# A change to a kernel

A Trainium2 kernel in raw Bass. Each change is traced through the code before it is run; then its result is given, and at the end why.

## The inputs

From the reference program:

~~~python
D_MODEL = 1024
BATCH = 1
SEQ = 128
DEPTH = 4
DEC_BATCH = 1
DEC_SEQ = 256
PAST_LEN = 128
GRID_W = 64
N_MIXERS = 3
N_HEADS = 16
N_KV_HEADS = 4
HEAD_DIM = 64
Q_PER_KV = N_HEADS // N_KV_HEADS
QKV_DIM = (N_HEADS + 2 * N_KV_HEADS) * HEAD_DIM
WINDOW = 128
BLOCK = 128
ROPE_THETA = 10000.0
MLA_HEADS = 16
MLA_Q_LORA = 384
MLA_KV_LORA = 256
MLA_NOPE = 64
MLA_ROPE = 32
MLA_V = 64
N_EXPERTS = 16
N_GROUPS = 4
EXPERTS_PER_GROUP = N_EXPERTS // N_GROUPS
TOP_K = 2
D_EXPERT = 256
EPS = 1e-6
N_LAYERS_A = (DEPTH + 2) // 3
N_LAYERS_B = (DEPTH + 1) // 3
N_LAYERS_C = DEPTH // 3
kernel_name = 'hybrid_dit_prefix_denoise_step'
~~~

The reference program's inputs, by name, type and shape:

~~~text
x_prompt: float32 [1, 128, 1024]
x_sample: float32 [1, 256, 1024]
cache_swa_k: float32 [1, 2, 128, 4, 64]
cache_swa_v: float32 [1, 2, 128, 4, 64]
cache_qkn_k: float32 [1, 1, 128, 4, 64]
cache_qkn_v: float32 [1, 1, 128, 4, 64]
cache_mla_ckv: float32 [1, 1, 128, 256]
cache_mla_kpe: float32 [1, 1, 128, 32]
c: float32 [1, 1024]
c_ctx: float32 [1024]
w_mod: float32 [4, 1024, 6144]
b_mod: float32 [4, 6144]
norm_mix: float32 [4, 1024]
norm_ffn: float32 [4, 1024]
swa_wqkv: float32 [2, 1024, 1536]
swa_wo: float32 [2, 1024, 1024]
swa_sink: float32 [2, 16]
qkn_wqkv: float32 [1, 1024, 1536]
qkn_wo: float32 [1, 1024, 1024]
qkn_qnorm: float32 [1, 64]
qkn_knorm: float32 [1, 64]
mla_wdq: float32 [1, 1024, 384]
mla_qnorm: float32 [1, 384]
mla_wuq: float32 [1, 384, 1536]
mla_wdkv: float32 [1, 1024, 288]
mla_kvnorm: float32 [1, 256]
mla_wukv: float32 [1, 256, 2048]
mla_wo: float32 [1, 1024, 1024]
w_router: float32 [1024, 16]
router_bias: float32 [16]
moe_w_gate: float32 [4, 16, 1024, 256]
moe_w_up: float32 [4, 16, 1024, 256]
moe_w_down: float32 [4, 16, 256, 1024]
final_norm: float32 [1024]
~~~

## The kernel

This version passes the check below. Parts that the changes do not touch are left out, as marked.

~~~python
from contextlib import ExitStack
import numpy as np
import concourse.bass as bass
from concourse import mybir
F32 = mybir.dt.float32
U32 = mybir.dt.uint32
BF16 = mybir.dt.bfloat16
ALU = mybir.AluOpType
ACT = mybir.ActivationFunctionType
AX = mybir.AxisListType
P = 128
D = 1024
KC = D // P
DEPTH = 4
KINDS = [0, 1, 2, 0]
STACK = [0, 0, 0, 1]
NB = 3
COND = [0, 1, 1]
NT = NB * P
H, G, DH = 16, 4, 64
E, DE = 16, 256
# ... lines 22 to 24 left out
FIXED = 4
# ... lines 26 to 30 left out
BLOCKS = SLOTS // P
LATE = 2
STORED = BLOCKS - LATE
FURTHER = NT - NARROW
PASSES = -(-FURTHER // P)
STEPS = PASSES * E
SLOT_ROWS = SLOTS + E * FURTHER
VC = 704
QKV_ORDER = (4, 0, 1, 2, 3, 5)
ROPED = (5, 10, 12, 17)
# ... lines 41 to 46 stand in the diff
NEG = -2.0 ** 100
def host_constants():
# ... lines 49 to 59 left out
    out = dict(ident=np.eye(P), masks=masks.reshape(P, 2 * P), rope64=rope(64).reshape(P, 128),
# ... lines 61 to 64 left out
               beyond=np.concatenate([r + P * np.arange(PASSES)[None],
# ... lines 66 to 74 left out
    late = [("mod", L, v, q) for v in range(2, 6) for q in range(4)]
# ... lines 76 to 81 left out
    units, at = {"first": late[:first]}, first
    for key, n in counts:
# ... lines 84 to 111 left out
    begin, end, mark = {}, {}, {}
# ... lines 113 to 116 left out
        for key in units:
# ... lines 118 to 121 left out
    for L in range(DEPTH):
# ... lines 123 to 145 left out
        at = run_mods(mods["route"][:4], now + 52.0)
# ... lines 147 to 158 left out
    name, L = key[0], key[1]
# ... lines 160 to 163 left out
    name, (L, phase) = key[0], phase_of(key)
# ... lines 165 to 168 left out
        late = (13,) if last_block(key[2]) < BLOCKS - 3 else tuple(range(6)) + (8, 9, 10, 11) if key[2] >= E - FIXED else ()
# ... lines 170 to 180 left out
    L, part = phase
    if part == "moe":
        late = {13: "mixed_in", 8: "heads", 9: "heads", 12: "heads"}
# ... lines 184 to 190 left out
    begin, end, mark = unit_times()
    waiting = sorted(begin, key=lambda key: (begin[key], end[key]))
    place, order, fills, free_at, now = {}, [], [0] * SLOT_COUNT, [0.0] * SLOT_COUNT, 0.0
# ... lines 194 to 202 left out
        free = {home: max(max(free_at[s], home_opens(s, phase, mark)) for s in home) for home in homes(key)}
        best = min(free, key=free.get)
        at = max(free[best], opens(key))
# ... lines 206 to 215 left out
        for n, key in enumerate(waiting[:AHEAD]):
# ... lines 217 to 219 left out
        at, _, key, home = min(found)
# ... lines 221 to 226 left out
def plan_jobs():
    order = [("cond", "v"), ("gains", "v")]
    alt = "va"
    for L in range(DEPTH):
        part = "qkv" if KINDS[L] < 2 else "lat"
        for n, (what, at) in enumerate(opening(L)):
# ... lines 233 to 241 left out
        else:
            order += [(("qlT", L, c), "v") for c in range(3)] + [(("ckvT", L, c), "a") for c in range(2)]
            order += [(("kpeT", L), "v")]
# ... lines 245 to 251 stand in the diff
        for b in range(NB):
            order += [(("wo", L, u, b), "w") for u in range(3)]
# ... lines 254 to 263 left out
    for n, (key, eng) in enumerate(order):
# ... lines 265 to 268 left out
def build(nc, A):
    ring_place, ring_order = plan_ring()
    jobs, job_at = plan_jobs()
    ctx = ExitStack()
    with ctx:
        def sb(name, shape):
            return ctx.enter_context(nc.sbuf_tensor(name, shape, F32))
        def sem(name):
            return ctx.enter_context(nc.semaphore(name))
# ... lines 278 to 284 left out
        kT = sb("kT", [P, 4, 4 * P])
        gbc = sb("gbc", [P, 2, 2, D])
        kc = sb("kc", [P, 4, 2, DH])
        ident = sb("ident", [P, P])
# ... lines 289 to 314 left out
        before = sb("before", [P, P])
# ... lines 316 to 326 left out
        beyond = sb("beyond", [P, 2 * PASSES])
# ... lines 328 to 330 left out
        id_of = ctx.enter_context(nc.sbuf_tensor("id_of", [P, BLOCKS], U32))
# ... lines 332 to 335 left out
        row_of = ctx.enter_context(nc.sbuf_tensor("row_of", [P, 2, NB], U32))
        beyond_of = ctx.enter_context(nc.sbuf_tensor("beyond_of", [P, 2, NB], U32))
        wk_early = sb("wk_early", [P, 2, NB])
# ... lines 339 to 344 stand in the diff
        ov_f = sb("ov_f", [P, 4])
        ov_idx = ctx.enter_context(nc.sbuf_tensor("ov_idx", [P, 2], U32))
        m_all = nc.dram_tensor("m_all", [DEPTH * 6, 4, 32, UC], F32).ap()
        h_rows = nc.dram_tensor("h_rows", [NT, D], F32).ap()
        ids = nc.dram_tensor("ids", [SLOT_ROWS, 1], U32).ap()
        y_slots = nc.dram_tensor("y_slots", [STORED * P, D], F32).ap()
        y_beyond = nc.dram_tensor("y_beyond", [E * FURTHER, D], F32).ap()
        qkv = work[:, 0:NB * 1536].rearrange("p (b n) -> p b n", b=NB)
        qT = work[:, NB * 1536:].rearrange("p (k n) -> p k n", k=8)
# ... lines 354 to 360 left out
        late = [xn[:, k, 0:NB * LATE * P].rearrange("p (b n) -> p b n", b=NB) for k in range(2)]
        lateT = hT[:, :, :].rearrange("p a n -> p (a n)")[:, 2 * D:2 * D + NB * LATE * P].rearrange(
            "p (i n) -> p i n", n=P)
        COMB = [(0, 1), (2, 3), (4, 5)]
        xg = hT[:, :, :].rearrange("p a n -> p (a n)")[:, 0:2 * D].rearrange("p (s n) -> p s n", s=2)
        ys = kT[:, :, :].rearrange("p a n -> p (a n)").rearrange("p (s n) -> p s n", s=2)
        ql = xn[:, 0:2, :].rearrange("p a n -> p (a n)")[:, 0:NB * MLA_Q].rearrange("p (b n) -> p b n", b=NB)
        qlT = hT[:, 0:3, :]
        ckvT = hT[:, 3:6, :].rearrange("p a n -> p (a n)")[:, 0:1024].rearrange("p (c n) -> p c n", c=2)
# ... lines 370 to 375 left out
        kpe = squares[:, 2560:2944].rearrange("p (b n) -> p b n", b=4)
# ... lines 377 to 391 left out
        bank = [ctx.enter_context(nc.psum_tensor(f"bank{i}", [P, 512], F32)) for i in range(8)]
        slot_full = [sem(f"slot_full{s}") for s in range(SLOT_COUNT)]
        slot_used = [sem(f"slot_used{s}") for s in range(SLOT_COUNT)]
        bank_full, freed_v, freed_a = sem("bank_full"), sem("freed_v"), sem("freed_a")
        const_in, cond_in, x_in, xs_in, cache_in, cols_ready, out_done = (sem(s) for s in
            ("const_in", "cond_in", "x_in", "xs_in", "cache_in", "cols_ready", "out_done"))
        gate_in = [sem("gate_in0"), sem("gate_in1")]
        first_in, second_in = [sem(f"first_in{b}") for b in range(NB)], [sem(f"second_in{b}") for b in range(NB)]
        mod_stored, mod_copied, mod_cols_in = [sem("mod_stored0"), sem("mod_stored1")], sem("mod_copied"), sem("mod_cols_in")
        v_chain, a_chain, p_chain = sem("v_chain"), sem("a_chain"), sem("p_chain")
        raw_silu, raw_ready, mod_ready, mod_full = (sem(s) for s in
            ("raw_silu", "raw_ready", "mod_ready", "mod_full"))
        sumsq, rstd_ready, xn_ready, wo_mul, x_mixed, x_moe_v = (sem(s) for s in
            ("sumsq", "rstd_ready", "xn_ready", "wo_mul", "x_mixed", "x_moe_v"))
        head_sq, head_ms, head_rstd, roped_v, qk_ready = (sem(s) for s in
            ("head_sq", "head_ms", "head_rstd", "roped_v", "qk_ready"))
        max_ready, probs, pt_full, pt_a, pt_v, o_full, o_ready, esink_done, rden_ready, r_full, r_copied = (sem(s) for s in
            ("max_ready", "probs", "pt_full", "pt_a", "pt_v", "o_full", "o_ready", "esink_done", "rden_ready", "r_full",
             "r_copied"))
        lat_sq, lat_rstd, states, wr_ready, first_ready, masks_ready = (sem(s) for s in
            ("lat_sq", "lat_rstd", "states", "wr_ready", "first_ready", "masks_ready"))
        freed = {"v": freed_v, "a": freed_a, "p": probs, "w": wo_mul}
        (gates_ready, au_full, sil_full, act_full, acT_full, acT_ready, y_full, y_lo, y_hi, ys_free) = (sem(s) for s in
            ("gates_ready", "au_full", "sil_full", "act_full", "acT_full", "acT_ready", "y_full", "y_lo", "y_hi",
             "ys_free"))
        rows_ready, wk_ready, over_ready, h_out, xT_full, xT_a, xT_v, ids_zeroed, ids_out, held_ready = (sem(s) for s in
            ("rows_ready", "wk_ready", "over_ready", "h_out", "xT_full", "xT_a", "xT_v",
             "ids_zeroed", "ids_out", "held_ready"))
# ... lines 420 to 426 stand in the diff
            ("ov_idx_ready", "ov_g_in", "ov_xT_full", "ov_xT_ready", "ov_w_in",
             "ov_au_full", "ov_sil", "ov_act", "ov_acT_full", "ov_acT_ready", "ov_y_full", "ov_y", "ov_y_out"))
        ov_chain, ov_done, ov_issued, ov_picked = sem("ov_chain"), sem("ov_done"), sem("ov_issued"), sem("ov_picked")
        ov_sum, mixed, ov_kept_done, ov_restored = sem("ov_sum"), sem("mixed"), sem("ov_kept_done"), sem("ov_restored")
        late_ready, late_turned, lateT_ready, cols_turned, comb_full = (sem(s) for s in
            ("late_ready", "late_turned", "lateT_ready", "cols_turned", "comb_full"))
        def job_bank(key):
            return bank[jobs[key][0] % 4]
# ... lines 435 to 441 left out
        def wait_evacuated(eng, *keys):
            for name in "va":
                cnt = [jobs[k][2] for k in keys if jobs[k][1] == name]
                if cnt:
                    eng.wait_ge(freed[name], max(cnt))
# ... lines 447 to 469 left out
        def pass_on(eng, ukey):
            eng.sem_inc(slot_used[ring_place[ukey][0]], 1)
        LAT = (("dq", 0, 256), ("dq", 1, 128), ("dkv", 0, 256), ("dkv", 1, 32))
        def last_reader_of(key):
            if key[0] in ("qkv", "wo", "uq") and key[3] == 2:
# ... lines 475 to 483 stand in the diff
        CHUNKS = {L: ([range(H)] if KINDS[L] < 2 else [range(4 * c, 4 * c + 4) for c in range(4)])
# ... lines 485 to 499 left out
        def dest(key):
            ps = job_bank(key)
# ... lines 502 to 519 left out
            if key[0] == "V":
                _, L, u, kb = key
                return V[:, kb, u * 512:(u + 1) * 512], ps[:, :]
# ... lines 523 to 531 stand in the diff
            raise KeyError(key)
        def further_passes(eng, L, step, after=None, blocks=None, ahead=None):
# ... lines 534 to 662 left out
        def _(pool):
            chain = [0]
            def link(ins):
                chain[0] += 1
                ins.then_inc(p_chain, 1)
                pool.wait_ge(p_chain, chain[0])
# ... lines 669 to 704 left out
            def rows_at(ap):
                return bass.IndirectOffsetOnAxis(ap=ap, axis=0)
# ... lines 707 to 710 left out
            for L in range(DEPTH):
# ... lines 712 to 727 left out
                if KINDS[L] == 2:
                    pool.dma_start(ckv[:, 3, 0:256], A["cache_mla_ckv"][0, s]).then_inc(cache_in, 16)
                    link(nc.gpsimd.memset(kpe[:, :, :], 0.0))
                    pool.dma_start(kpe[:, 3, 64:96], A["cache_mla_kpe"][0, s]).then_inc(cache_in, 16)
                    pool.wait_ge(lat_sq, 1)
                    rms_power(small[:, 8:14], small[:, 14:20], 1, lat_rstd)
                if kind < 2:
                    sk, sv = (("state_swa_k", "state_swa_v"), ("state_qkn_k", "state_qkn_v"))[kind]
                    wait_evacuated(pool, ("qkv", L, 4, 0), ("qkv", L, 5, 0))
# ... lines 737 to 739 left out
                else:
# ... lines 741 to 746 stand in the diff
                pool.wait_ge(slot_used[14], released(14, *phases_to(L, "main")))
# ... lines 748 to 762 left out
                pool.wait_ge(ids_ready, L + 1)
                def block_in(blk):
                    if blk > 2:
                        pool.wait_ge(xT_full, BLOCKS * L + blk - 1)
                    nc.gpsimd.indirect_dma_start(xg[:, blk % 2, :], None, h_rows, rows_at(id_of[:, blk:blk + 1]),
                                                 bounds_check=last_token, oob_is_err=False).then_inc(g_in[blk % 2], 16)
                def stored_at(blk):
                    return 16 * ((STORED + 1 - blk % 2) // 2 * L + blk // 2 + 1)
# ... lines 771 to 780 stand in the diff
                if L > 0:
                    pool.wait_ge(comb_full, 6 * L)
                    pool.sem_inc(ys_free, LATE)
                for blk in range(STORED):
                    if blk in (0, 4):
                        pool.wait_ge(far_ids, 2 * L + 1 + blk // 4)
# ... lines 787 to 846 left out
        def _(act):
            chain = [0]
            def link(ins):
                chain[0] += 1
                ins.then_inc(a_chain, 1)
                act.wait_ge(a_chain, chain[0])
            def free(ins):
                ins.then_inc(freed_a, 1)
# ... lines 855 to 912 left out
            for L in range(DEPTH):
# ... lines 914 to 937 left out
                else:
                    evacuate(*[("lat", L, u, b) for u in range(4) for b in (1, 2)])
                    wait_evacuated(act, *[("lat", L, u, b) for u in range(4) for b in range(NB)])
                    for b in range(NB):
                        nc.scalar.activation(squares[:, 448 * b:448 * b + 384], ql[:, b, :], ACT.Square, scale=384 ** -0.5,
                                             accum_out=small[:, 8 + b:9 + b])
                        last = nc.scalar.activation(kT[:, b, 0:256], ckv[:, b, 0:256], ACT.Square,
                                                    scale=256 ** -0.5, accum_out=small[:, 11 + b:12 + b])
                    last.then_inc(lat_sq, 1)
# ... lines 947 to 954 left out
                if kind == 2:
                    act.wait_ge(states, 32 * (L + 1))
# ... lines 957 to 971 stand in the diff
                        for odd in range(2):
                            h = 2 * j + odd
                            act.wait_ge(max_ready, 4 * n + 2 * half + odd + 1)
                            if n > 0:
                                act.wait_ge(pt_full, 4 * (n - 1) + 2 * half + odd + 1)
# ... lines 977 to 995 left out
                    def spread_rden(j):
# ... lines 997 to 1000 left out
                        nc.scalar.copy(r_bc[:, j % 2, :], bank[7][:, 0:NT]).then_inc(r_copied, 1)
                    pairs = range(heads[0] // 2, heads[-1] // 2 + 1)
                    for j in pairs:
# ... lines 1004 to 1008 left out
                        if kind == 0:
# ... lines 1010 to 1015 stand in the diff
                        norm_out(2 * L + 1, b)
                wait_bank_full(act, ("router", L, 0))
                free(nc.scalar.copy(part_logits[:, 0:2 * P], job_bank(("router", L, 0))[:, 0:2 * P]))
# ... lines 1019 to 1060 left out
        def _(dve):
            V_ = nc.vector
            chain = [0]
            def link(ins):
                chain[0] += 1
                ins.then_inc(v_chain, 1)
                dve.wait_ge(v_chain, chain[0])
            def free(ins):
                ins.then_inc(freed_v, 1)
# ... lines 1070 to 1204 left out
            def slot_rows(L, picks):
# ... lines 1206 to 1218 left out
                for b in range(NB):
                    last = V_.tensor_scalar(first_of[:, b, :], slot_no[:, 0:P], row_f[:, 0, b:b + 1], None, ALU.is_equal)
                link(last)
                for b in range(NB):
                    last = V_.scalar_tensor_tensor(out=first_of[:, b, :], in0=slot_no[:, 0:P],
                                                   scalar=row_f[:, 1, b:b + 1], in1=first_of[:, b, :],
                                                   op0=ALU.is_equal, op1=ALU.add)
                last.then_inc(first_ready, 1)
            def near_rows(L):
                link(V_.tensor_scalar(row_next[:, :, :], row_f[:, :, :], float(-P), None, ALU.add))
                for b in range(NB):
                    last = V_.tensor_scalar(near[:, b, :], slot_no[:, 0:2 * P], row_next[:, 0, b:b + 1], None,
                                            ALU.is_equal)
                link(last)
                for b in range(NB):
                    last = V_.scalar_tensor_tensor(out=near[:, b, :], in0=slot_no[:, 0:2 * P],
                                                   scalar=row_next[:, 1, b:b + 1], in1=near[:, b, :],
                                                   op0=ALU.is_equal, op1=ALU.add)
# ... lines 1237 to 1243 stand in the diff
                of_slot = late[i % 2]
                link(V_.tensor_scalar(row_next[:, :, :], row_f[:, :, :], float(-(3 + 2 * i) * P), None, ALU.add))
                for b in range(NB):
                    last = V_.tensor_scalar(of_slot[:, b, :], slot_no[:, :], row_next[:, 0, b:b + 1], None,
                                            ALU.is_equal)
                link(last)
                for b in range(NB):
                    last = V_.scalar_tensor_tensor(out=of_slot[:, b, :], in0=slot_no[:, :],
                                                   scalar=row_next[:, 1, b:b + 1], in1=of_slot[:, b, :],
                                                   op0=ALU.is_equal, op1=ALU.add)
                last.then_inc(far_ready, 1)
# ... lines 1255 to 1261 stand in the diff
                link(V_.tensor_scalar(of_cond[:, 1, first_blk:last_blk], id_of[:, first_blk:last_blk], P - 0.5, None,
                                      ALU.is_ge))
# ... lines 1264 to 1269 left out
            def late_rows(L):
# ... lines 1271 to 1274 left out
                for b in range(NB):
                    for k in range(2):
                        last = V_.tensor_scalar(late[k][:, b, :], slot_no[:, :], row_late[:, k, b:b + 1],
                                                wk[:, k, b:b + 1], ALU.is_equal, ALU.mult)
                link(last)
                V_.tensor_tensor(late[0], late[0], late[1], ALU.add).then_inc(late_ready, 1)
# ... lines 1281 to 1304 left out
            for L in range(DEPTH):
                kind = KINDS[L]
# ... lines 1307 to 1322 left out
                if L == 0:
# ... lines 1324 to 1329 stand in the diff
                    V_.tensor_copy(start_of[:, 0:FIXED], ebase[:, 0:FIXED])
                    link(V_.tensor_copy(cap_of[:, 0:FIXED], ecap[:, 0:FIXED]))
                if kind < 2:
                    def sum_squares(i, u):
                        heads = 4 if u < 4 else 8
# ... lines 1335 to 1338 left out
                    def normalise(i, u):
                        hv, sq = unit_heads(u)
                        heads = 4 if u < 4 else 8
# ... lines 1342 to 1346 left out
                        V_.tensor_tensor(hv, hv, gain.to_broadcast([P, NB, heads, DH]), ALU.mult).then_inc(qk_ready, 1)
# ... lines 1348 to 1368 left out
                else:
# ... lines 1370 to 1372 left out
                    dve.wait_ge(cache_in, 16 * (3 * 2 + 2))
                    for b in range(NB):
# ... lines 1375 to 1377 left out
                                                op1=ALU.mult)
                        last = V_.tensor_copy(kpe[:, b, 64:96], ckv[:, b, 256:288])
                    link(last)
                    rope(dve, V_, kpe[:, 1:3, 64:96].unsqueeze(2), rope32[:, :, :, :], 16, squares[:, 1024:], link, roped_v)
                    for c in range(3):
                        key = ("qlT", L, c)
                        wait_bank_full(dve, key)
                        free(V_.tensor_scalar(qlT[:, c, :], job_bank(key)[:, 0:NT], gT[:, 64 + c:65 + c], None,
                                              ALU.mult))
# ... lines 1387 to 1393 stand in the diff
                    dve.wait_ge(roped_v, ROPED[L] - 1)
                    rope(dve, V_, qkv[:, 1:3, :].rearrange("p b (h d) -> p b h d", d=DQK)[:, :, :, 64:96],
                         rope32[:, :, :, :], 16, xn[:, :, :].rearrange("p b n -> p (b n)"), link, roped_v)
                    evacuate(*[("V", L, u, kb) for u in range(2) for kb in range(4)])
                qscale = (DH if kind < 2 else DQK) ** -0.5
                def maxima(j, half):
                    for odd in range(2):
                        h, key = 2 * j + odd, ("S", L, j, half, odd)
                        wait_bank_full(dve, key)
                        for b, c0, w in PARTS[half]:
                            last = V_.tensor_reduce(neg_max[:, h, b:b + 1], job_bank(key)[:, c0:c0 + w], AX.X, ALU.max,
                                                    negate=True)
                        if kind == 0:
                            link(last)
                            at = neg_max[:, h, 2 * half:2 + half]
                            last = V_.tensor_scalar(at, at, sink[:, SW[L], 1, h:h + 1], None, ALU.min)
                        last.then_inc(max_ready, 1)
# ... lines 1411 to 1426 left out
                def finish_pair(j):
                    n = L * 8 + j
                    dve.wait_ge(o_full, n + 1)
                    dve.wait_ge(r_copied, n + 1)
# ... lines 1431 to 1445 stand in the diff
                    maxima(pairs[0], 0)
                    for j in pairs:
# ... lines 1448 to 1453 left out
                        if j < pairs[-1]:
# ... lines 1455 to 1460 stand in the diff
                        g = 12 * L + 4 * b + u
# ... lines 1462 to 1489 left out
                def gated_out(blk):
# ... lines 1491 to 1495 left out
                    for half, evacuated in enumerate((y_lo, y_hi)):
                        cols = slice(half * 512, (half + 1) * 512)
# ... lines 1498 to 1504 left out
                for blk in range(BLOCKS):
# ... lines 1506 to 1512 left out
                        gated_out(blk - 1)
# ... lines 1514 to 1519 stand in the diff
                    if blk == 2:
# ... lines 1521 to 1526 stand in the diff
                    if blk == 6 and L < DEPTH - 1:
# ... lines 1528 to 1535 left out
                def step(n, q, e):
# ... lines 1537 to 1540 left out
                    V_.tensor_tensor(ov_f[:, 1:2], beyond[:, bass.ds(q, 1)], ov_f[:, 0:1], ALU.min).then_inc(ov_chain, 1)
# ... lines 1542 to 1615 left out
        def _(pe):
# ... lines 1617 to 1621 left out
            def mm(out, lhsT, rhs, start, stop):
                return pe.matmul(out, lhsT, rhs, start=start, stop=stop)
# ... lines 1624 to 1676 left out
            for L in range(DEPTH):
# ... lines 1678 to 1706 left out
                else:
# ... lines 1708 to 1711 left out
                    pe.wait_ge(roped_v, ROPED[L] - 1)
                    pe.wait_ge(cache_in, 16 * 8)
# ... lines 1714 to 1720 left out
                    for c in range(2):
                        key = ("ckvT", L, c)
                        wait_bank_free(pe, key)
                        for b in range(4):
                            ins = pe.transpose(job_bank(key)[:, b * P:(b + 1) * P], ckv[:, b, c * P:(c + 1) * P],
                                               ident[:, :])
                        done(ins)
# ... lines 1728 to 1734 stand in the diff
                    for u in range(3):
# ... lines 1736 to 1750 left out
                def scores(j, half):
# ... lines 1752 to 1758 stand in the diff
                    b = 1 + half
                    for key, (r, q, kk) in zip(keys, at):
                        ins = mm(job_bank(key)[:, 0:384], qT[r, q, b * P:(b + 1) * P], kT[r, kk, P:4 * P],
# ... lines 1762 to 1771 left out
                def turn(j, half, odd):
                    n = L * 8 + j
                    pe.wait_ge(probs, 4 * n + 2 * half + odd + 1)
                    if 2 * n + half > 0:
                        pe.wait_ge((pt_v, pt_a)[odd], 2 * n + half)
# ... lines 1777 to 1810 left out
                if kind < 2:
                    if kind == 1:
                        pe.wait_ge(qk_ready, 5)
                    pe.wait_ge(roped_v, ROPED[L])
                    pe.wait_ge(cache_in, 16 * (3, 6, 0, 11)[L])
                    wait_evacuated(pe, *[("qkv", L, u, b) for u in range(6) for b in range(NB)])
# ... lines 1817 to 1823 left out
                    for g in range(G):
                        key = ("kT", L, g)
                        wait_bank_free(pe, key)
                        for b in range(4):
                            src = (qkv[:, b, 1024 + g * P:1024 + (g + 1) * P] if b < 3 else
                                   kc[:, g, :, :].rearrange("p t d -> p (t d)"))
                            ins = pe.transpose(job_bank(key)[:, b * P:(b + 1) * P], src, ident[:, :])
# ... lines 1831 to 1842 stand in the diff
                            wait_evacuated(pe, *[("uq", L, 2, b) for b in range(NB)],
                                           *[("V", L, 1, kb) for kb in range(4)])
# ... lines 1845 to 1855 stand in the diff
                    if L == 0:
# ... lines 1857 to 2030 left out
                def slot_ids():
                    pe.wait_ge(near_ready, L + 1)
                    n = max(n for n in range(jobs["rank", L][0] + 1) if n % 4 == 3)
                    pe.wait_ge(freed[job_at[n][1]], job_at[n][2])
# ... lines 2035 to 2048 stand in the diff
                for blk in range(BLOCKS):
# ... lines 2050 to 2087 left out
    ins = ["x_prompt", "x_sample", "cache_swa_k", "cache_swa_v", "cache_qkn_k", "cache_qkn_v", "cache_mla_ckv",
           "cache_mla_kpe", "c", "c_ctx", "w_mod", "b_mod", "norm_mix", "norm_ffn", "swa_wqkv", "swa_wo", "swa_sink",
           "qkn_wqkv", "qkn_wo", "qkn_qnorm", "qkn_knorm", "mla_wdq", "mla_qnorm", "mla_wuq", "mla_wdkv",
           "mla_kvnorm", "mla_wukv", "mla_wo", "w_router", "router_bias", "moe_w_gate", "moe_w_up", "moe_w_down",
           "final_norm"]
# ... lines 2093 to 2096 left out
def kernel(**inputs):
# ... lines 2098 to 2104 left out
    for name, a in given.items():
        arrays[f"in_{name}"] = a
        A[name] = nc.dram_tensor(f"in_{name}", a.shape, mybir.dt.from_np(a.dtype), kind="ExternalInput").ap()
    for name, shape in outs.items():
        A[name] = nc.dram_tensor(f"out_{name}", shape, F32, kind="ExternalOutput").ap()
# ... lines 2110 to 2112 left out
~~~

## The check

Each version is built for the chip and then run in the instruction-level simulator with its race detector on. The run must end, and the outputs must be finite and agree with the reference within bounds. A version can fail by a data race, a semaphore race, a deadlock, NaN or inf, wrong values, a read of memory that it has not written, or a refusal by the build. The simulator fills memory that was never written with NaN and refuses most reads of bytes that still belong to an earlier tile.

## Change 1, to the kernel above

~~~diff
--- before.py
+++ after.py
@@ -41,6 +41,7 @@
 GATE_UP = ((0, 1), (2, 3), (8, 9), (10, 11))
 DOWN = (4, 5, 6, 7, 12)
 BIG = 1e6
+NONE = 1024.0
 SLOT_COUNT = 15
 MLA_Q, MLA_KV, ROPE, DQK = 384, 256, 32, 96
 EPS = 1e-6
@@ -245,7 +246,7 @@
             order += [(("uq", L, u, b), alt[b % 2]) for u in range(3) for b in range(NB)]
             order += [(("V", L, u, kb), alt[kb % 2]) for u in range(2) for kb in range(4)]
             for c in range(4):
-                order += [(("kT", L, h), alt[h % 2]) for h in range(4 * c, 4 * c + 4)]
+                order += [(("kT", L, h), alt[h // 2 % 2]) for h in (4 * c, 4 * c + 2)]
                 order += [(("qT", L, h), alt[h % 2]) for h in range(4 * c, 4 * c + 4)]
                 order += [(("S", L, j, half, odd), "p") for j in (2 * c, 2 * c + 1) for half in range(2) for odd in range(2)]
         order += [(("modc", L, 1), "v")]
@@ -339,6 +340,10 @@
         row_late = sb("row_late", [P, 2, NB])
         wsum = sb("wsum", [P, NB])
         load = sb("load", [P, E])
+        id_less = sb("id_less", [P, NB])
+        own_slot = sb("own_slot", [P, STORED])
+        out_f = sb("out_f", [P, STORED])
+        out_of = ctx.enter_context(nc.sbuf_tensor("out_of", [P, STORED], U32))
         of_cond = sb("of_cond", [P, 2, BLOCKS])
         over_f = sb("over_f", [1, 2 * DEPTH + 3])
         over = ctx.enter_context(nc.sbuf_tensor("over", [1, 2 * DEPTH + 3], U32))
@@ -420,7 +425,8 @@
         opening_cols = sem("opening_cols")
         near_ready, near_issued, ids_full, ids_ready, ov_t_in = (sem(s) for s in
             ("near_ready", "near_issued", "ids_full", "ids_ready", "ov_t_in"))
-        far_ready, far_full, far_ids = (sem(s) for s in ("far_ready", "far_full", "far_ids"))
+        far_ready, far_full, far_ids, outs_ready = (sem(s) for s in ("far_ready", "far_full", "far_ids", "outs_ready"))
+        y_zeroed = sem("y_zeroed")
         g_in, y_out = [sem("g_in0"), sem("g_in1")], [sem("y_out0"), sem("y_out1")]
         (ov_idx_ready, ov_g_in, ov_xT_full, ov_xT_ready, ov_w_in, ov_au_full, ov_sil,
          ov_act, ov_acT_full, ov_acT_ready, ov_y_full, ov_y, ov_y_out) = (sem(s) for s in
@@ -475,9 +481,12 @@
                 return key[:3]
             if key[0] == "lat" and key[3] == 2:
                 return (LAT[key[2]][0], key[1], LAT[key[2]][1])
-            if key[0] == "kT" and KINDS[key[1]] == 2 and key[2] % 8 == 7:
+            if key[0] == "kT" and KINDS[key[1]] == 2 and key[2] % 8 == 6:
                 return ("ukv", key[1], key[2] // 8)
             return None
+        def pair_places(key):
+            h, ps = key[2], job_bank(key)
+            return [(kT[odd * 64:(odd + 1) * 64, h % 4 + odd, :], ps[odd * 64:(odd + 1) * 64, :]) for odd in range(2)]
         def mine(key, name):
             return jobs[key][1] == name
         SW = {0: 0, 3: 1}
@@ -523,9 +532,7 @@
             if key[0] == "ckvT":
                 return ckvT[:, key[2], :], ps[:, :]
             if key[0] == "kT":
-                if KINDS[key[1]] < 2:
-                    return kT[:, key[2], :], ps[:, :]
-                return kT[0:64, key[2] % 4, :], ps[0:64, :]
+                return kT[:, key[2], :], ps[:, :]
             if key[0] == "hrow":
                 rows = xn[:, key[2], :].rearrange("p (k c j) -> p c j k", k=KC, c=KC)
                 return rows[:, 4 * key[3]:4 * key[3] + 4], ps[:, :].rearrange("p (c j k) -> p c j k", c=4, k=KC)
@@ -741,6 +748,11 @@
                     pool.wait_ge(roped_v, ROPED[L] - 1)
                     pool.dma_start(A["state_mla_ckv"][0, s], ckv[:, 0, 0:256]).then_inc(states, 16)
                     pool.dma_start(A["state_mla_kpe"][0, s], kpe[:, 0, 64:96]).then_inc(states, 16)
+                if L == 0:
+                    wait_evacuated(pool, *[("qkv", L, u, b) for u in range(6) for b in range(NB)])
+                    link(nc.gpsimd.memset(xg[:, 0, :], 0.0))
+                    for blk in range(STORED):
+                        pool.dma_start(y_slots[blk * P:(blk + 1) * P, :], xg[:, 0, :]).then_inc(y_zeroed, 16)
                 pool.wait_ge(slot_used[13], released(13, *phases_to(L, "main")))
                 load_gate(L, 0)
                 load_columns(L, 1)
@@ -771,10 +783,14 @@
                 def block_out(blk):
                     pool.wait_ge(y_lo, BLOCKS * L + blk + 2)
                     pool.wait_ge(y_hi, BLOCKS * L + blk + 2)
-                    pool.dma_start(y_slots[blk * P:(blk + 1) * P, :], ys[:, blk % 2, :]).then_inc(y_out[blk % 2], 16)
+                    pool.wait_ge(outs_ready, 2 * L + 1 + (blk > 2))
+                    nc.gpsimd.indirect_dma_start(y_slots, rows_at(out_of[:, blk:blk + 1]), ys[:, blk % 2, :], None,
+                                                 bounds_check=last_stored, oob_is_err=False).then_inc(y_out[blk % 2], 16)
                 def stored(blk):
                     pool.wait_ge(y_out[blk % 2], stored_at(blk))
                     pool.sem_inc(ys_free, 1)
+                if L == 0:
+                    pool.wait_ge(y_zeroed, 16 * STORED)
                 block_in(1)
                 block_in(2)
                 pool.sem_inc(near_issued, 1)
@@ -957,15 +973,22 @@
                 qscale = (DH if kind < 2 else DQK) ** -0.5
                 for heads in CHUNKS[L]:
                     keys = ([("qT", L, p) for p in range(8)] + [("kT", L, g) for g in range(G)] if kind < 2 else
-                            [("kT", L, h) for h in heads] + [("qT", L, h) for h in heads])
+                            [("kT", L, h) for h in heads[::2]] + [("qT", L, h) for h in heads])
                     for key in keys:
                         if not mine(key, "a"):
                             continue
-                        if key[0] == "kT":
+                        if key[0] == "kT" and kind < 2:
                             evacuate(key)
                             continue
                         wait_bank_full(act, key)
-                        rws = P if kind < 2 else DQK
+                        if key[0] == "kT":
+                            if last_reader_of(key):
+                                pass_on(act, last_reader_of(key))
+                            for dst, src in pair_places(key):
+                                last = nc.scalar.copy(dst, src)
+                            free(last)
+                            continue
+                        rws = P if kind < 2 or key[2] % 2 else DQK
                         free(nc.scalar.mul(qT[0:rws, key[2] % 8, :], job_bank(key)[0:rws, 0:NT], qscale))
                     def exps(j, half):
                         n = L * 8 + j
@@ -1010,6 +1033,8 @@
                             sinks(j)
                         turn(j, 1)
                     spread_rden(pairs[-1])
+                if L == 0:
+                    act.wait_ge(y_zeroed, 16 * STORED)
                 for b in range(NB):
                     norm_in(2 * L + 1, b)
                     if b < 2:
@@ -1237,7 +1262,7 @@
                 last.then_inc(near_ready, 1)
             def near_ids(L):
                 dve.wait_ge(ids_full, L + 1)
-                V_.tensor_copy(id_of[:, 0:3], bank[3][:, 0:3]).then_inc(ids_ready, 1)
+                V_.tensor_scalar(id_of[:, 0:3], bank[3][:, 0:3], NONE, None, ALU.add).then_inc(ids_ready, 1)
             def far_rows(L, i):
                 if i == 2:
                     dve.wait_ge(far_full, 3 * L + 1)
@@ -1255,7 +1280,13 @@
                 dve.wait_ge(far_ready, 3 * L + i + 1)
             def far_ids_out(L, i, first_blk, last_blk):
                 dve.wait_ge(far_full, 3 * L + i + 1)
-                V_.tensor_copy(id_of[:, first_blk:last_blk], bank[3][:, first_blk:last_blk]).then_inc(far_ids, 1)
+                V_.tensor_scalar(id_of[:, first_blk:last_blk], bank[3][:, first_blk:last_blk], NONE, None,
+                                 ALU.add).then_inc(far_ids, 1)
+            def filled_slots(first_blk, last_blk):
+                link(V_.tensor_scalar(out_f[:, first_blk:last_blk], id_of[:, first_blk:last_blk], NT - 0.5, BIG,
+                                      ALU.is_ge, ALU.mult))
+                V_.tensor_tensor(out_of[:, first_blk:last_blk], out_f[:, first_blk:last_blk],
+                                 own_slot[:, first_blk:last_blk], ALU.add).then_inc(outs_ready, 1)
             def conditions(first_blk, last_blk):
                 V_.tensor_scalar(of_cond[:, 0, first_blk:last_blk], id_of[:, first_blk:last_blk], P - 0.5, None,
                                  ALU.is_lt)
@@ -1324,6 +1355,9 @@
                     dve.wait_ge(const_in, 16 * 18)
                     V_.tensor_copy(ident_h[:, :], ident[:, :])
                     V_.tensor_copy(own_id[:, :], beyond[:, 0:NB])
+                    V_.tensor_scalar(id_less[:, :], beyond[:, 0:NB], -NONE, None, ALU.add)
+                    for blk in range(STORED):
+                        V_.tensor_scalar(own_slot[:, blk:blk + 1], beyond[:, 0:1], float(blk * P), None, ALU.add)
                     V_.tensor_copy(masks_h[:, :, :], masks[:, :, :]).then_inc(masks_ready, 1)
                     for w in range(2):
                         V_.tensor_scalar(sink[:, w, 1, :], sink[:, w, 0, :], -1.0, None, ALU.mult)
@@ -1387,7 +1421,8 @@
                     key = ("kpeT", L)
                     wait_bank_full(dve, key)
                     for j in range(4):
-                        last = V_.tensor_copy(kT[64:96, j, :], job_bank(key)[64:96, :])
+                        rws = slice(0, 64) if j % 2 else slice(64, 96)
+                        last = V_.tensor_copy(kT[rws, j, :], job_bank(key)[rws, :])
                     free(last)
                     evacuate(*[("uq", L, u, b) for u in range(3) for b in range(NB)])
                     wait_evacuated(dve, *[("uq", L, u, b) for u in range(3) for b in range(NB)])
@@ -1431,15 +1466,22 @@
                     V_.tensor_tensor(oT[:, j, :], bank[6][:, 0:NT], r_bc[:, j % 2, :], ALU.mult).then_inc(o_ready, 1)
                 for heads in CHUNKS[L]:
                     keys = ([("qT", L, p) for p in range(8)] + [("kT", L, g) for g in range(G)] if kind < 2 else
-                            [("kT", L, h) for h in heads] + [("qT", L, h) for h in heads])
+                            [("kT", L, h) for h in heads[::2]] + [("qT", L, h) for h in heads])
                     for key in keys:
                         if not mine(key, "v"):
                             continue
-                        if key[0] == "kT":
+                        if key[0] == "kT" and kind < 2:
                             evacuate(key)
                             continue
                         wait_bank_full(dve, key)
-                        rws = P if kind < 2 else DQK
+                        if key[0] == "kT":
+                            if last_reader_of(key):
+                                pass_on(dve, last_reader_of(key))
+                            for dst, src in pair_places(key):
+                                last = V_.tensor_copy(dst, src)
+                            free(last)
+                            continue
+                        rws = P if kind < 2 or key[2] % 2 else DQK
                         free(V_.tensor_scalar(qT[0:rws, key[2] % 8, :], job_bank(key)[0:rws, 0:NT], qscale, None,
                                               ALU.mult))
                     pairs = range(heads[0] // 2, heads[-1] // 2 + 1)
@@ -1455,6 +1497,8 @@
                             maxima(j + 1, 0)
                     finish_pair(pairs[-1])
                 mod_columns(L, 1)
+                if L == 0:
+                    dve.wait_ge(y_zeroed, 16 * STORED)
                 dve.wait_ge(gate_in[0], 32 * (L + 1))
                 for b in range(NB):
                     for u in range(4):
@@ -1514,6 +1558,7 @@
                     if blk == 0:
                         dve.wait_ge(ids_ready, L + 1)
                         conditions(0, 3)
+                        filled_slots(0, 3)
                         dve.wait_ge(gate_in[1], 32 * (L + 1))
                         far_ids_out(L, 1, 3, 7)
                         far_rows(L, 2)
@@ -1521,6 +1566,7 @@
                         far_ids_out(L, 2, 7, 9)
                         dve.wait_ge(far_ids, 2 * L + 2)
                         conditions(3, BLOCKS)
+                        filled_slots(3, STORED)
                     gate_of_slots(L, blk)
                     if blk == 2:
                         late_rows(L)
@@ -1728,7 +1774,9 @@
                     key = ("kpeT", L)
                     wait_bank_free(pe, key)
                     for b in range(4):
-                        ins = pe.transpose(job_bank(key)[0:DQK, b * P:(b + 1) * P], kpe[:, b, :], ident[:, :])
+                        pe.transpose(job_bank(key)[0:DQK, b * P:(b + 1) * P], kpe[:, b, :], ident[:, :])
+                    for b in range(4):
+                        ins = pe.transpose(job_bank(key)[0:64, b * P:(b + 1) * P], kpe[:, b, 32:96], ident[:, :])
                     done(ins)
                     wait_evacuated(pe, *[("qlT", L, c) for c in range(3)], *[("ckvT", L, c) for c in range(2)],
                                    ("kpeT", L))
@@ -1752,7 +1800,7 @@
                     if kind < 2:
                         at = [(slice(0, 64), j, j // 2), (slice(64, 128), j, j // 2)]
                     else:
-                        at = [(slice(0, DQK), (2 * j + odd) % 8, (2 * j + odd) % 4) for odd in range(2)]
+                        at = [(slice(0, P if odd else DQK), (2 * j + odd) % 8, (2 * j + odd) % 4) for odd in range(2)]
                     keys = [("S", L, j, half, odd) for odd in range(2)]
                     for key in keys:
                         wait_bank_free(pe, key)
@@ -1831,12 +1879,14 @@
                         done(ins)
                 for heads in CHUNKS[L]:
                     if kind == 2:
-                        for h in heads:
+                        for h in heads[::2]:
                             key = ("kT", L, h)
                             wait_bank_free(pe, key)
                             w = unit(("ukv", L, h // 8)).rearrange("p (c h n) -> p c h n", c=2, h=8)
                             for c in range(2):
-                                ins = mm(job_bank(key)[0:64, :], w[:, c, h % 8, 0:64], ckvT[:, c, :], c == 0, c == 1)
+                                for odd in range(2):
+                                    ins = mm(job_bank(key)[odd * 64:(odd + 1) * 64, :], w[:, c, h % 8 + odd, 0:64],
+                                             ckvT[:, c, :], c == 0, c == 1)
                             done(ins)
                         if heads[0] == 0:
                             pe.wait_ge(roped_v, ROPED[L])
@@ -1845,11 +1895,16 @@
                         for h in heads:
                             key = ("qT", L, h)
                             wait_bank_free(pe, key)
+                            at = h * DQK
                             for b in range(NB):
-                                ins = pe.transpose(job_bank(key)[0:DQK, b * P:(b + 1) * P],
-                                                   qkv[:, b, h * DQK:(h + 1) * DQK], ident[:, :])
+                                cols = slice(b * P, (b + 1) * P)
+                                if h % 2 == 0:
+                                    ins = pe.transpose(job_bank(key)[0:DQK, cols], qkv[:, b, at:at + DQK], ident[:, :])
+                                    continue
+                                pe.transpose(job_bank(key)[:, cols], qkv[:, b, at - 64:at + 64], ident[:, :])
+                                ins = mm(job_bank(key)[32:64, cols], qkv[:, b, at + 64:at + DQK], ident[:, :], True, True)
                             done(ins)
-                        wait_evacuated(pe, *[(w, L, h) for h in heads for w in ("qT", "kT")])
+                        wait_evacuated(pe, *[("qT", L, h) for h in heads], *[("kT", L, h) for h in heads[::2]])
                     else:
                         wait_evacuated(pe, *[("qT", L, p) for p in range(8)], *[("kT", L, g) for g in range(G)])
                     pairs = range(heads[0] // 2, heads[-1] // 2 + 1)
@@ -2035,14 +2090,14 @@
                     for blk in range(3):
                         for b in range(NB):
                             at = first_of[:, b, :] if blk == 0 else near[:, b, (blk - 1) * P:blk * P]
-                            ins = mm(bank[3][:, blk:blk + 1], at, beyond[:, b:b + 1], b == 0, b == NB - 1)
+                            ins = mm(bank[3][:, blk:blk + 1], at, id_less[:, b:b + 1], b == 0, b == NB - 1)
                     ins.then_inc(ids_full, 1)
                 def far_products(i):
                     pe.wait_ge(far_ready, 3 * L + i + 1)
                     for at in range(2):
                         blk = 3 + 2 * i + at
                         for b in range(NB):
-                            ins = mm(bank[3][:, blk:blk + 1], late[i % 2][:, b, at * P:(at + 1) * P], beyond[:, b:b + 1],
+                            ins = mm(bank[3][:, blk:blk + 1], late[i % 2][:, b, at * P:(at + 1) * P], id_less[:, b:b + 1],
                                      b == 0, b == NB - 1)
                     ins.then_inc(far_full, 1)
                 gather_rows(BLOCKS * L)
~~~

### Trace

1. The hunks in order.
 - Constant `NONE = 1024.0`.
 - `plan_jobs`: two kT jobs per MLA chunk instead of four, engine `alt[h // 2 % 2]`.
 - New SBUF `id_less`, `own_slot`, `out_f`, `out_of`; new semaphores `outs_ready`, `y_zeroed`.
 - `last_reader_of` tests `% 8 == 6`; new `pair_places`; `dest` loses its MLA kT case.
 - Pool at L = 0: memset of `xg[:, 0, :]`, seven DMAs zeroing `y_slots`; `block_out` becomes an indirect scatter waiting on `outs_ready`.
 - ACT and DVE: pair evacuation of kT, 128 rows of qT for odd heads, waits on `y_zeroed`.
 - DVE: ids get `NONE` added; `filled_slots` is new; kpeT goes to rows 0:64 of odd kT places.
 - PE: kpeT, kT, qT and scores reshaped; ids multiplied by `id_less`.

2. Job list. For c = 0 the kT keys are h = 0 (`alt[0]`, v) and h = 2 (`alt[1]`, a); for c = 3 they are 12 (v) and 14 (a). PE issues `heads[::2]`, then four qT, then S, the same order as the list. Each chunk drops two jobs and the layer drops eight, so banks modulo 4 after the layer are as before. Are odd kT keys still looked up? The printed lookups (ACT, DVE, PE, `wait_evacuated`) all use `heads[::2]`.

3. Ring release. The old key h = 7 was on "a"; the new h = 6 and h = 14 are on "a". `wait_bank_full(act, key)` precedes `pass_on(act, ...)`, so both ukv matmuls of that job have finished. One increment per unit remains, from the same engine.

4. kT matmuls. For h = 0: order c0/odd0, c0/odd1, c1/odd0, c1/odd1 in one bank. Does the start of odd1 clear the bits of odd0? Outputs are partitions 0:64 and 64:128, quadrants 0-1 and 2-3. The Trainium skill (PSUM page) says `first_mm` clears bank × written quadrants, and groups in different quadrants are independent. `done(ins)` sits on the last matmul, and matmuls complete in program order. `pair_places` for h = 2 gives kT[0:64, 2] and kT[64:128, 3]; for h = 14 likewise. Shapes are [64, 512] on both sides.

5. kpeT. First transposes fill rows 0:96 of the bank with kpe columns 0:96; the second set overwrites rows 0:64 with columns 32:96. `memset(kpe[:, :, :], 0.0)` left columns 0:64 zero, so rows 0:32 are zero and rows 32:64 are the rope part; rows 64:96 keep the rope part for even places. DVE copies 0:64 to j = 1, 3 and 64:96 to j = 0, 2. All four places are then completed by step 4: even uses rows 0:96, odd uses 0:128. The pair copies never touch the rope rows, so these survive all four chunks.

6. qT. Head 1: at = 96; transpose of columns 32:160 gives rows 0:64 = head 0 columns 32:96 and rows 64:128 = head 1 nope (96:160). Then `mm` writes rows 32:64 with columns 160:192, head 1's rope. Rows 0:32 hold head 0's nope half, finite, and meet zero rows of kT. Head 15: at = 1440, columns 1376:1504, rope 1504:1536, inside 1536. The matmul has M = 32 at partition 32, a legal column tile, with K at partition 0. It starts, so it overwrites; its clearing of quadrant 1 hurts nothing because no later write accumulates. Scores for odd contract 128 rows: rope at 32:64, nope at 64:128 on both sides. The value equals the old 96-row product. The roped and evacuated waits still stand before the first qT.

7. Can chunk c+1 overwrite kT while chunk c's scores read it? ACT and DVE finish their pair loops first, DVE via `finish_pair`, which waits `o_full`; ACT's exps wait `max_ready`, which follows the S matmuls. Ordered.

8. Ids. A filled slot sums id − 1024, then +1024 returns the id exactly; an empty slot gives 1024. `id_less` is written by DVE at L = 0 after `const_in`; PE reads it after `near_ready`, incremented by a later DVE instruction past several chain waits. `conditions` on 1024 chooses the second condition, harmless.
 The gather of an empty slot is above `last_token`, hence skipped. Is the old xg row unwritten? xg is flat hT 0:2048, filled on all partitions by the norm transposes, and `lateT` starts at 2048. Stale rows are finite, and their results get no storage or weight zero.

9. Zeroing. Is hT still read when Pool memsets it? `wait_evacuated` covers all 18 qkv jobs, so their matmuls have ended. `link` waits for the memset before the DMAs. The next writers of xg's part of hT at L = 0, through norm on ACT and DVE, follow `wait_ge(y_zeroed, 16 * STORED)`: 112, the full total of seven DMAs, so no partial count can satisfy it. Pool waits the same before `block_in`, so the scatters follow. Nothing printed makes qkv depend on a later Pool line, so no cycle appears.

10. Scatter. `filled_slots(0, 3)` increments `outs_ready` to 2L+1, `filled_slots(3, 7)` to 2L+2; `block_out(0..2)` waits 2L+1, `block_out(3..6)` 2L+2. Does DVE reach blk 2 before Pool needs block 3? y_lo for block 3 follows DVE's blk 2 iteration, and `far_full` does not need block 3's store. `id_of` is read after `ids_ready` or `far_ids` 2L+2. Empty slots get 1e6 + own, out of bounds; filled ones get blk·128 + p, all distinct, so scatters in flight touch disjoint rows. `y_out` still gains 16 per block. `last_stored` is not in the printed lines; its definition lies among those left out near `rows_at`.
 Rewriting `out_of` at L+1 comes after that layer's combine, which needs the stored blocks; those waits are partly left out.

11. New tiles add under 200 bytes per partition. Operands: DVE reads PSUM as its only tensor input and writes SBUF; the Pool memset is in SBUF. All legal.

12. No fault follows from the printed lines. The riskiest access is the indirect scatter into `y_slots`, closed by `outs_ready`, distinct rows and the 112 wait; the unseen `last_stored` and how overlapping scatters are judged remain as residual doubt. The forecast is a pass.

Verdict before the run: it passes the check (chance of passing: 72 in 100).

### Result

The version passed the check.

## Why change 1 passed

A near version was refused by the build:

~~~text
AssertionError: matmul: the stationary operand (lhsT) lowers to [[16384, 128], [128, 2], [1, 64]], which must be a [K, M] pattern with exactly one free dimension (got 3 dims including the partition dim); slice or rearrange lhsT so its free dims merge (the compiler back end: "RHS AP can only have one free dimension")
  line 2139, in kernel: build(nc, A)
  line 1635, in build: @block.tensor
  line 1862, in _: ins = mm(job_bank(key)[:, :], w[:, c, h % 8:h % 8 + 2, 0:64], ckvT[:, c, :],
  line 1643, in mm: return pe.matmul(out, lhsT, rhs, start=start, stop=stop)
~~~

From that version to this one (the hunks that bear on the fault; 18 others are left out):

~~~diff
--- before.py
+++ after.py
@@ -1860,6 +1885,7 @@
                             w = unit(("ukv", L, h // 8)).rearrange("p (c h n) -> p c h n", c=2, h=8)
                             for c in range(2):
-                                ins = mm(job_bank(key)[:, :], w[:, c, h % 8:h % 8 + 2, 0:64], ckvT[:, c, :],
-                                         c == 0, c == 1)
+                                for odd in range(2):
+                                    ins = mm(job_bank(key)[odd * 64:(odd + 1) * 64, :], w[:, c, h % 8 + odd, 0:64],
+                                             ckvT[:, c, :], c == 0, c == 1)
                             done(ins)
                         if heads[0] == 0:
~~~

The place where the near version broke is the stationary operand of the paired kT product. The unit is viewed as `"p (c h n) -> p c h n"` with c=2, h=8. The refusal lowers `w[:, c, h % 8:h % 8 + 2, 0:64]` to `[[16384, 128], [128, 2], [1, 64]]`: two heads 128 elements apart, of which 64 are taken. The gap keeps the two free dims from merging, and the builder's rule, stated in the message, is a [K, M] pattern with exactly one free dimension.

This version loops `for odd in range(2)` and passes `w[:, c, h % 8 + odd, 0:64]`, which has one free dimension of 64, into `job_bank(key)[odd * 64:(odd + 1) * 64, :]`.

The split opens two accumulation groups in one bank, with both `c == 0` products issued before either `c == 1`. By the Trainium skill's PSUM page, a start clears bits per bank and written quadrant; rows 0:64 and 64:128 are separate quadrants, so neither group loses its partial sum. `done(ins)` follows the last of the four matmuls. The near run stopped at this line, so its other differences were not run.

On a chip. No chip run of this version is shown, and a pass in the simulator leaves that open.

The trace in hindsight. No step's conclusion is false; step 3's "both ukv matmuls" is a miscount, since the paired job has four, as step 4 lists, and its wait covers all four. Step 4 decided the accumulation risk: two groups, separate quadrants, `done` on the last matmul. It did not look at the shape of the stationary operand, the one thing the near version's run shows to be decisive; step 11 checked VectorE and Pool operands only. Recounted: 18 qkv jobs, 16 × 7 = 112, and 96 bytes of new tiles agree.

Step 8's "filled on all partitions by the norm transposes" and `last_token`, and step 10's combine waits, rest on left-out lines. The pass settles that `last_stored` is defined and, in the simulator only, that the scatter meets no race.

To carry over. When one matmul is made to serve two heads, work out the lowered pattern of its stationary slice: a gap between the heads leaves two free dims, which the builder refuses. If it is split into two groups that are open at once in one bank and both start, check that their outputs lie in different quadrants.
